# A change to a kernel

A Trainium2 kernel in raw Bass. Each change is traced through the code before it is run; then its result is given, and at the end why.

## The inputs

From the reference program:

~~~python
D_MODEL = 1024
BATCH = 1
SEQ = 1024
DEPTH = 1
DEC_BATCH = 8
DEC_SEQ = 16
PAST_LEN = 1024
CHUNK = 64
A_PAST_CHUNKS = 8
A_BAND = A_PAST_CHUNKS + 1
A_REACH = A_PAST_CHUNKS * CHUNK
N_HEADS_A = 8
HEAD_DIM_A = 64
WIDTH_A = N_HEADS_A * HEAD_DIM_A
REL_CLIP = 128
N_HEADS_B = 4
HEAD_DIM_B = 128
WIDTH_B = N_HEADS_B * HEAD_DIM_B
CONV_W = 4
B_CONV_DIM = 3 * WIDTH_B
N_HEADS_X = 4
HEAD_DIM_X = D_MODEL // N_HEADS_X
N_MEM = 256
D_FF = 2816
EPS = 1e-6
OFF_A = 0
OFF_B = OFF_A + 3 * WIDTH_A
OFF_Z = OFF_B + B_CONV_DIM
OFF_BETA = OFF_Z + WIDTH_B
OFF_DECAY = OFF_BETA + N_HEADS_B
OFF_GATE = OFF_DECAY + N_HEADS_B
N_IN = OFF_GATE + 2 * D_MODEL
kernel_name = 'hybrid_stream_band_attn_gated_delta_step'
~~~

The reference program's inputs, by name, type and shape:

~~~text
x_prompt: float32 [1, 1024, 1024]
x_sample: float32 [8, 16, 1024]
cache_a_k: float32 [1, 8, 512, 8, 64]
cache_a_v: float32 [1, 8, 512, 8, 64]
state_b_conv: float32 [1, 8, 3, 1536]
state_b_s: float32 [1, 8, 4, 128, 128]
cache_mem_k: float32 [1, 8, 256, 4, 256]
cache_mem_v: float32 [1, 8, 256, 4, 256]
mem_prompt: float32 [1, 256, 1024]
ffn1_norm: float32 [1, 1024]
ffn1_w_gate: float32 [1, 1024, 2816]
ffn1_w_up: float32 [1, 1024, 2816]
ffn1_w_down: float32 [1, 2816, 1024]
mix_norm: float32 [1, 1024]
w_in: float32 [1, 1024, 5640]
a_rel_bias: float32 [1, 8, 257]
b_conv_w: float32 [1, 4, 1536]
b_a_log: float32 [1, 4]
b_dt_bias: float32 [1, 4]
b_out_norm: float32 [1, 128]
w_branch_a: float32 [1, 512, 1024]
w_branch_b: float32 [1, 512, 1024]
w_mix_out: float32 [1, 1024, 1024]
xattn_norm: float32 [1, 1024]
mem_norm: float32 [1, 1024]
xattn_wq: float32 [1, 1024, 1024]
xattn_wk: float32 [1, 1024, 1024]
xattn_wv: float32 [1, 1024, 1024]
xattn_wo: float32 [1, 1024, 1024]
ffn2_norm: float32 [1, 1024]
ffn2_w_gate: float32 [1, 1024, 2816]
ffn2_w_up: float32 [1, 1024, 2816]
ffn2_w_down: float32 [1, 2816, 1024]
final_norm: float32 [1024]
~~~

## The kernel

This version passes the check below. Parts that the changes do not touch are left out, as marked.

~~~python
from contextlib import ExitStack
import numpy as np
import concourse.bass as bass
from concourse import mybir
F32 = mybir.dt.float32
F32R = mybir.dt.float32r
ALU = mybir.AluOpType
ACT = mybir.ActivationFunctionType
AX_X = mybir.AxisListType.X
P = 128
D = 1024
KD = D // P
SEQ = 1024
DB, DS = 8, 16
T = SEQ + DB * DS
# ... lines 16 to 19 left out
HA, DHA, REACH, REL = 8, 64, 512, 128
HB, DHB, CW = 4, 128, 4
HX, DHX, NMEM = 4, 256, 256
WIN = REACH + P
# ... lines 24 to 29 left out
RING = 3
# ... lines 31 to 33 left out
        self.sem = ctx.enter_context(nc.semaphore(name))
        self.base = 0
    def at(self, k):
        return self.base + k
# ... lines 38 to 42 left out
    same = sharing(j, turn)
    at = same.index(j)
# ... lines 45 to 72 left out
def split_units(pool, k, turns, jobs, norm=None):
    turn = len(jobs)
    def one(i, j):
        s, same = slot(j, turn), sharing(j, turn)
# ... lines 77 to 79 left out
        pool.wait_ge(k.raw_landed[s].sem, k.raw_landed[s].at(16 * len(same) * i + 16 * (same.index(j) + 1)))
# ... lines 81 to 107 left out
        for i, (wh, wl, xh, xl) in enumerate(tiles):
# ... lines 109 to 118 left out
class Filler:
    PIECES = 3 * KD
    def __init__(self, main, units, plan, ahead=0):
        self.main, self.units, self.plan, self.ahead = main, units, plan, ahead
        self.count = 3 * units
        assert sum(plan) == self.count * self.PIECES, sum(plan)
    def jobs(self):
        return tuple(3 * (u + 1) for u in range(self.main + self.units))
    def products(self, k, pe, i, place, xh, xl):
        turn, per_turn = self.main + self.units, 3 * (self.main + self.units)
        first = sum(self.plan[:place])
        for m in range(first, first + self.plan[place]):
            g, r = 3 * self.main + m // self.PIECES, m % self.PIECES
            u, n, part, c = g // 3, g % 3, r // KD, r % KD
            if r == 0:
                if n == 0:
                    pe.wait_ge(k.unit_split.sem, k.unit_split.at(turn * i + (turn * self.ahead + u + 1)))
                pe.wait_ge(k.evacuated.sem, k.evacuated.at(per_turn * i + (per_turn * self.ahead + g + 1)))
            w = (k.w_lo if part == 2 else k.w_hi)[slot(u, turn)]
            mm = pe.matmul(k.ps[g % 2][:, 0:THIRD], w[:, c * P:(c + 1) * P],
                           (xl if part == 1 else xh)[:, c, n * THIRD:(n + 1) * THIRD], start=(r == 0),
                           stop=(r == self.PIECES - 1))
            if r == self.PIECES - 1:
                mm.then_inc(k.dense_done.sem, 1)
    def finished(self, place, places=1):
        a = sum(self.plan[:place])
        b = sum(self.plan[:place + places])
        return [3 * self.main + g for g in range(self.count) if a < (g + 1) * self.PIECES <= b]
def ffn_phase(nc, k, name, norm, x, xh, xl, work, bias_rows=None):
# ... lines 148 to 153 left out
    with nc.Block() as block:
# ... lines 155 to 218 left out
        def _(dve):
# ... lines 220 to 223 left out
            with dve.Fori(0, turns) as i:
                for c in range(2):
                    for n in range(3):
# ... lines 227 to 232 left out
                        dve.tensor_tensor(hid[:, j % 2, :], up, gate[:, n, :], ALU.mult).then_inc(k.hid_made.sem, 1)
# ... lines 234 to 240 left out
                for n in range(3):
                    for d in range(KD):
                        dve.wait_ge(k.dense_done.sem, k.dense_done.at(JOBS * i + (g + 1)))
                        xs = x[:, d, n * THIRD:(n + 1) * THIRD]
                        dve.scalar_tensor_tensor(out=xs, in0=k.ps[g % NPS][:, 0:THIRD], scalar=0.5, in1=xs,
                                                 op0=ALU.mult, op1=ALU.add).then_inc(k.x_added.sem, 1)
# ... lines 247 to 261 left out
class Norm:
# ... lines 263 to 267 left out
        self.rinv = nc.alloc_sbuf_tensor_at(name + "_rinv", [P, 2, cols], F32,
                                            offset=work + 8 * KD * cols if rinv_at is None else rinv_at)
# ... lines 270 to 286 left out
    def root(self, act, n):
# ... lines 288 to 295 left out
        act.activation(r, r, ACT.Exp, scale=-0.5).then_inc(s.nrinv.sem, 1)
# ... lines 297 to 309 left out
    def upper(self, act, n):
        s = self.s
        for h in range(2):
            c = slice(4 * h, 4 * h + 4)
            act.wait_ge(s.nscaled.sem, s.nscaled.at(2 * n + h + 1))
            act.activation(self.hi[:, c, self.cols(n)], self.tmp[:, n % 2, c, :], ACT.Copy).then_inc(s.nhi.sem, 1)
# ... lines 316 to 333 left out
    def vector(self, dve, both=False):
# ... lines 335 to 372 left out
class Core:
    def __init__(self, nc, ctx):
        self.nc, self.ctx, self.tokens, self.next_unit = nc, ctx, [], 0
        self.turn_sizes, self.phase, self.ahead, self.split_ahead = (2 * KD, 6, 7, 4, KD, KD, 2, KD, 6), 0, 0, False
        at = (nc.sbuf_base + 63) // 64 * 64
        self.ones = nc.alloc_sbuf_tensor_at("ones", [P, P], F32, offset=at)
        self.ident = nc.alloc_sbuf_tensor_at("ident", [P, P], F32, offset=at + 512)
# ... lines 380 to 389 left out
        self.psum = ctx.enter_context(nc.psum_tensor("psum", [P, 8, 512], F32))
        self.ps = [self.psum[:, b, :] for b in range(8)]
# ... lines 392 to 400 left out
        self.loaded = self.counter("loaded")
        self.table_loaded, self.rows_made = self.counter("table_loaded"), self.counter("rows_made")
        self.rows_stored = self.counter("rows_stored")
        self.v_turned, self.vn_ready = self.counter("v_turned"), self.counter("vn_ready")
        self.qbd_zero, self.qbd_ready, self.masked = self.counter("qbd_zero"), self.counter("qbd_ready"), self.counter("masked")
        self.scored, self.biased, self.maxed = self.counter("scored"), self.counter("biased"), self.counter("maxed")
        self.exped, self.inverted, self.normed = self.counter("exped"), self.counter("inverted"), self.counter("normed")
# ... lines 408 to 413 stand in the diff
        self.merged, self.gated = self.counter("merged", 2), self.counter("gated")
        self.squared = self.counter("squared")
        self.lned = self.counter("lned")
        self.sq_summed = self.counter("sq_summed")
        self.rooted = self.counter("rooted")
# ... lines 419 to 474 left out
    def counter(self, name, tokens=0):
        s = Counter(self.nc, self.ctx, name)
        if tokens:
            self.tokens.append((s, tokens))
        return s
class BiasRows:
    def __init__(self, nc, k, work):
        self.k, self.far = k, NBIAS - (2 * REL + 1)
        self.rows = nc.alloc_sbuf_tensor_at("bias_rows", [P, HA, NBIAS], F32, offset=work)
# ... lines 484 to 486 left out
    def spread(self, dve):
        dve.wait_ge(self.k.table_loaded.sem, self.k.table_loaded.at(16))
        dve.tensor_copy(self.rows[:, :, 0:self.far], self.rows[:, :, self.far:self.far + 1]
                        .to_broadcast([P, HA, self.far])).then_inc(self.k.rows_made.sem, 1)
    def store(self, act):
        act.wait_ge(self.k.rows_made.sem, self.k.rows_made.at(1))
        act.dma_start(self.k.bias_dram[:, 0:HA * NBIAS], self.rows[:].rearrange("p h m -> p (h m)"))\
# ... lines 494 to 496 left out
def attention_phase(nc, k, make_norm, decay, xh, xl, x, x_to, work):
    at = [work]
    def sb(name, shape):
        t = nc.alloc_sbuf_tensor_at(name, shape, F32, offset=at[0])
# ... lines 501 to 507 stand in the diff
    bias, bias_s = sb("a_bias", [P, 2, WIN]), sb("a_bias_s", [P, REACH + DS])
    nmax, rsum, rinv = sb("a_nmax", [P, 2]), sb("a_rsum", [P, 2]), sb("a_rinv", [P, 2])
    decay.rows = q
    norm = make_norm(at[0])
# ... lines 512 to 528 stand in the diff
            decay.load(sp)
            def store_x():
                for c in range(KD):
                    sp.dma_start(x_to[c], x[:, c, :]).then_inc(k.loaded.sem, 16)
            load_units(sp, k, k.next_unit, PAIRS, 7, then=store_x)
        @block.gpsimd
        def _(pool):
# ... lines 536 to 597 stand in the diff
                for u in range(3):
                    pe.wait_ge(k.unit_split.sem, k.unit_split.at(7 * i + (u + 1)))
                    for n in range(3):
                        g = 3 * u + n
                        pe.wait_ge(k.evacuated.sem, k.evacuated.at(DONE * i + max(g + 1, 2)))
                        tiles = [(k.w_hi[u][:, c * P:(c + 1) * P], k.w_lo[u][:, c * P:(c + 1) * P],
                                  xh[:, c, :], xl[:, c, :]) for c in range(KD)]
                        product(pe, k.ps[g % ND][:, 0:THIRD], tiles, n * THIRD, (n + 1) * THIRD)\
                            .then_inc(k.dense_done.sem, 1)
                pe.wait_ge(k.evacuated.sem, k.evacuated.at(DONE * i + (9 + ND)))
                for t in range(8):
                    mm = pe.transpose(psT[:, t * P:(t + 1) * P], vt[:, t * P:(t + 1) * P], k.ident[:, :])
                mm.then_inc(k.v_turned.sem, 1)
                for b in range(DB):
# ... lines 612 to 630 stand in the diff
            def evacuate(i, g):
                act.wait_ge(k.dense_done.sem, k.dense_done.at(DONE * i + (g + 1)))
                u, n = g // 3 - 3, g % 3
                row, src = stash[:, u % 2, :], k.ps[g % ND]
                if n == 0:
                    act.wait_ge(k.kv_slot[u % 2].sem, k.kv_slot[u % 2].at(32 * i + (16 * (u // 2) + 32)))
                if u == 3:
                    act.activation(row[:, n * THIRD:(n + 1) * THIRD], src[:, 0:THIRD], ACT.Copy)\
                        .then_inc(k.evacuated.sem, 1)
                elif n < 2:
                    act.activation(row[:, CW - 1 + n * THIRD:CW - 1 + (n + 1) * THIRD], src[:, 0:THIRD], ACT.Copy)\
                        .then_inc(k.evacuated.sem, 1)
                else:
                    act.activation(row[:, CW - 1 + 2 * THIRD:PADP], src[:, 0:THIRD - P], ACT.Copy)
# ... lines 645 to 647 left out
                if n == 2:
                    act.wait_ge(k.evacuated.sem, k.evacuated.at(DONE * i + (g + 1 + ND)))
# ... lines 650 to 653 left out
            with act.Fori(0, PAIRS) as i:
                act.wait_ge(k.valued.sem, k.valued.at(STEPS * i + 1))
                loads = []
                for h in range(2):
                    loads.append((bias[:, h, :], shifted[2 * i + h][:, 0:WIN]))
                    for b in range(4):
                        r = 32 * b + 16 * h
                        loads.append((bias_s[r:r + 16, :], shifted[2 * i + h][0:16, 0:REACH + DS]))
                for dst, src in loads:
                    act.dma_start(dst, src).then_inc(k.a_loaded.sem, 16)
                for g in range(9):
                    if g == 3:
                        act.wait_ge(k.kv_stored.sem, k.kv_stored.at(32 * i + 32))
                    act.wait_ge(k.dense_done.sem, k.dense_done.at(DONE * i + (g + 1)))
                    dst = (q, kt, vt)[g // 3][:, (g % 3) * THIRD:(g % 3 + 1) * THIRD]
                    act.activation(dst, k.ps[g % ND][:, 0:THIRD], ACT.Copy,
                                   scale=DHA ** -0.5 if g < 3 else 1.0).then_inc(k.evacuated.sem, 1)
                    if g == 5:
# ... lines 672 to 730 stand in the diff
            act.wait_ge(k.ya_stored.sem, k.ya_stored.at(16 * PAIRS + 16))
            act.wait_ge(k.kv_stored.sem, k.kv_stored.at(32 * PAIRS + 32))
            for b in range(2):
                act.wait_ge(k.kv_slot[b].sem, k.kv_slot[b].at(32 * PAIRS + 32))
        @block.vector
        def _(dve):
            decay.split_weights(dve)
            norm.vector(dve)
# ... lines 739 to 746 stand in the diff
                for h in range(2):
# ... lines 748 to 789 stand in the diff
    decay.done()
# ... lines 791 to 798 stand in the diff
def delta_constants():
    j, i = np.arange(P)[:, None], np.arange(P)[None, :]
    same = j // DS == i // DS
    out = [j <= i, (j <= i) & same, np.where(j <= i, 0, NEG), np.where((j <= i) & same, 0, NEG), same]
    for level in range(7):
        half = 1 << level
        out.append((i // (2 * half) == j // (2 * half)) & (i % (2 * half) >= half) & (j % (2 * half) < half))
    streams = (j // DS) == np.arange(DB)[None, :]
# ... lines 807 to 810 left out
class Decay:
    def __init__(self, nc, k):
        NM = 12
        at = [SBUF_END - 4 * (NM * P + DB) - 3 * 4 * KD * 8 - 32 * 3 - 736 - 3 * 160]
        def sb(name, shape, dt=F32):
            t = nc.alloc_sbuf_tensor_at(name, shape, dt, offset=at[0])
            at[0] += (4 * int(np.prod(shape[1:])) + 31) // 32 * 32
            return t
# ... lines 819 to 828 left out
        self.per = sb("b_per", [P, HB, 5, NT_TILES])
        self.t1, self.t2, self.t3 = (sb(n, [P, HB, NT_TILES]) for n in ("b_t1", "b_t2", "b_t3"))
        self.banks, self.raw, self.sums = (k.ps[7], k.ps[2], k.ps[3]), k.ps[7][:, 400:], k.ps[3]
    def load(self, sp):
        k = self.k
        for dst, src in ((self.consts[:], k.b_consts), (self.w8[:], k.w_beta_decay),
                         (self.rate[:], k.a_log.partition_broadcast(P)), (self.dtb[:], k.dt_bias.partition_broadcast(P)),
                         (self.gn[:], k.b_gain)):
            sp.dma_start(dst, src).then_inc(k.b_loaded.sem, 16)
    def products(self, pe, norm, xh, xl):
        k = self.k
        pe.wait_ge(k.pre_split.sem, k.pre_split.at(2))
        for n in range(3):
            for h in range(2):
                pe.wait_ge(norm.s.nsplit[h].sem, norm.s.nsplit[h].at(n + 1))
            tiles = [(self.w8h[:, c, :], self.w8l[:, c, :], xh[:, c, :], xl[:, c, :]) for c in range(KD)]
            product(pe, self.banks[n][0:8, 0:THIRD], tiles, n * THIRD, (n + 1) * THIRD).then_inc(k.pre_third.sem, 1)
        pe.wait_ge(k.pre_copied.sem, k.pre_copied.at(3))
        for t in range(NT_TILES):
            mm = pe.transpose(self.raw[:, 8 * t:8 * t + 8], self.rows[0:8, t * P:(t + 1) * P], k.ident[0:8, 0:8])
        mm.then_inc(k.pre_pe.sem, 1)
# ... lines 850 to 852 left out
        for dst, m16, m in ((0, self.upto16, self.upto), (64, self.same16, k.ones[:, :])):
# ... lines 854 to 856 left out
    def scalar_before(self, act):
        k, t2, t3 = self.k, self.t2, self.t3
        act.wait_ge(k.b_loaded.sem, k.b_loaded.at(80))
        act.activation(self.rate[:, :], self.rate[:, :], ACT.Exp).then_inc(k.pre_act.sem, 1)
        act.wait_ge(k.pre.sem, k.pre.at(1))
        act.activation(t2[:], t2[:], ACT.Exp).then_inc(k.pre_act.sem, 1)
        act.wait_ge(k.pre.sem, k.pre.at(4))
        act.activation(t3[:], t3[:], ACT.Exp).then_inc(k.pre_act.sem, 1)
        act.wait_ge(k.pre_act.sem, k.pre_act.at(3))
        act.activation(t3[:], t3[:], ACT.Ln, bias=1.0).then_inc(k.pre_act.sem, 1)
    def scalar_behind(self, act):
        k, t2, t3 = self.k, self.t2, self.t3
        act.wait_ge(k.pre.sem, k.pre.at(10))
        act.activation(t2[:], t2[:], ACT.Exp).then_inc(k.pre_act.sem, 1)
        act.wait_ge(k.pre_act.sem, k.pre_act.at(5))
        act.wait_ge(k.pre.sem, k.pre.at(12))
        act.activation(self.per[:, :, 2, :], t3[:], ACT.Exp).then_inc(k.pre_act.sem, 1)
# ... lines 874 to 887 left out
    def vector_before(self, dve):
# ... lines 889 to 891 left out
        dve.tensor_scalar(t2[:], self.both(0), -1.0, None, ALU.mult).then_inc(k.pre.sem, 1)
# ... lines 893 to 895 left out
        dve.tensor_scalar(t3[:], t1[:], -1.0, None, ALU.mult).then_inc(k.pre.sem, 1)
# ... lines 897 to 899 left out
        dve.tensor_scalar(t2[:], t2[:], 1.0, None, ALU.add).then_inc(k.pre.sem, 1)
        dve.wait_ge(k.pre.sem, k.pre.at(5))
        dve.reciprocal(self.per[:, :, 0, :], t2[:]).then_inc(k.pre.sem, 1)
# ... lines 903 to 906 left out
        dve.scalar_tensor_tensor(out=t1[:], in0=t1[:], scalar=-1.0, in1=self.rate[:, :].unsqueeze(2).to_broadcast(wide),
                                 op0=ALU.mult, op1=ALU.mult).then_inc(k.pre.sem, 1)
    def vector_behind(self, dve):
        k, t1, t2, t3, per = self.k, self.t1, self.t2, self.t3, self.per
# ... lines 911 to 916 left out
        dve.tensor_scalar(per[:, :, 3, 8:9], gc1, -1.0, None, ALU.mult).then_inc(k.pre.sem, 1)
        dve.wait_ge(k.pre.sem, k.pre.at(11))
        dve.tensor_tensor(t3[:, :, 0:8], gl8, per[:, :, 3, 0:8], ALU.add)
        dve.tensor_tensor(t3[:, :, 8:9], gl1, per[:, :, 3, 8:9], ALU.add).then_inc(k.pre.sem, 1)
# ... lines 921 to 932 left out
def delta_phase(nc, k, decay, xh, xl, work):
    at = [work]
    def sb(name, shape, dt=F32):
        t = nc.alloc_sbuf_tensor_at(name, shape, dt, offset=at[0])
        at[0] += (4 * int(np.prod(shape[1:])) + 31) // 32 * 32
        return t
# ... lines 939 to 941 left out
    level_mask, streams, gn, per = decay.level_mask, decay.streams, decay.gn, decay.per
# ... lines 943 to 958 left out
    S = sb("b_S", [P, 2, P])
# ... lines 960 to 969 left out
    ND = 2
# ... lines 971 to 976 left out
    filler = Filler(0, 4, plan)
# ... lines 978 to 985 left out
    with nc.Block() as block:
        @block.sync
        def _(sp):
            def projections(i):
                if not isinstance(i, int):
                    sp.wait_ge(k.wu_done.sem, k.wu_done.at(3 * i))
                for dst, src in ((cst[:], k.conv_state[i]), (cw[:], k.conv_w[i])):
                    sp.dma_start(dst, src).then_inc(k.conv_loaded.sem, 16)
# ... lines 994 to 1128 left out
        def _(act):
            def evacuate(i, place):
                evacuate_these(i, filler.finished(place))
            def evacuate_these(i, products):
                for g in products:
# ... lines 1134 to 1136 left out
                    act.activation(stash[:, b, :], k.ps[g % ND][:, 0:THIRD], ACT.Copy).then_inc(k.evacuated.sem, 1)
                    act.wait_ge(k.evacuated.sem, k.evacuated.at(12 * i + (g + 1 + ND)))
                    act.dma_start(k.gate_dram[4 * i + g // 3][:, third(g % 3)], stash[:, b, :])\
                        .then_inc(k.kv_slot[b].sem, 16)
            with act.Fori(0, HB) as i:
# ... lines 1142 to 1159 left out
                def square(r, src):
                    if r >= 2:
                        act.wait_ge(k.sq_summed.sem, k.sq_summed.at(9 * i + (r - 1)))
                    act.activation(sq[:, r % 2, :], src, ACT.Square).then_inc(k.squared.sem, 1)
                def root(r, scale):
# ... lines 1165 to 1173 left out
                    act.activation(rr[:, r % 2, :], rr[:, r % 2, :], ACT.Exp, scale=-0.5).then_inc(k.rooted.sem, 1)
# ... lines 1175 to 1182 left out
                for g in range(3):
                    act.wait_ge(k.rows_spread.sem, k.rows_spread.at(3 * i + (g + 1)))
                    act.activation(eg[:, third(g)], k.ps[2][:, 0:THIRD], ACT.Exp).then_inc(k.eg_ready.sem, 1)
                    act.wait_ge(k.dt_args.sem, k.dt_args.at(3 * i + (g + 1)))
                    act.activation(DT[:, third(g)], DT[:, third(g)], ACT.Exp).then_inc(k.dt_ready.sem, 1)
# ... lines 1188 to 1191 left out
                for g in range(3):
                    act.wait_ge(k.y_turned.sem, k.y_turned.at(3 * i + (g + 1)))
                    act.activation(X[:, third(g)], k.ps[2 + g][:, 0:THIRD], ACT.Copy).then_inc(k.x_started.sem, 1)
                for r in range(LV):
# ... lines 1196 to 1198 left out
                    act.activation(P1[:, third(r % 3)], bank(2, r)[:, 0:THIRD], ACT.Copy).then_inc(k.p1_ready.sem, 1)
# ... lines 1200 to 1202 left out
                for g in range(3):
                    act.wait_ge(k.wu_done.sem, k.wu_done.at(3 * i + (g + 1)))
                    act.activation(wT[:, third(g)], k.ps[2][:, 0:THIRD], ACT.Copy).then_inc(k.w_ready.sem, 1)
# ... lines 1206 to 1234 left out
        def _(dve):
            dve.memset(wz, 0.0)
            def convolution(i, ahead):
# ... lines 1238 to 1247 left out
                def tap(c, j):
                    pp, ss = pad[:, c, 0:PADP], pad[:, c, PADP:].rearrange("p (b c) -> p b c", c=PADS)
                    out = before_silu[c]
                    yp, ys = out[:, 0:SEQ], out[:, SEQ:T].rearrange("p (b c) -> p b c", c=DS)
# ... lines 1252 to 1501 left out
    for c, src in sources:
# ... lines 1503 to 1521 left out
def merge_phase(nc, k, sources, yh, yl, hi, lo, work, stage):
# ... lines 1523 to 1526 left out
    st = [nc.alloc_sbuf_tensor_at(f"e_st{b}", [P, KD, THIRD], F32, offset=at + RING * 4 * T) for b, at in enumerate(stage)]
# ... lines 1528 to 1605 left out
def residual_phase(nc, k, x, xh, xl, sources=None, work=None, x_from=None):
    order = job_order(KD)
    if sources:
        st = [nc.alloc_sbuf_tensor_at(f"r_st{b}", [P, KD, THIRD], F32, offset=work + 4 * KD * THIRD * b) for b in range(2)]
# ... lines 1610 to 1663 left out
def cross_phase(nc, k, make_norm, xh, xl, room1, room2):
    at = {1: room1, 2: room2}
    def sb(name, room, shape):
        t = nc.alloc_sbuf_tensor_at(name, shape, F32, offset=at[room])
        at[room] += (4 * int(np.prod(shape[1:])) + 31) // 32 * 32
        return t
# ... lines 1670 to 1674 left out
    sc, pt = sb("x_sc", 1, [P, 2, NMEM]), sb("x_pt", 1, [P, 2, 2, P])
    oc = sb("x_o", 2, [P, 2, 2, P])
    nmax, rsum, rinv = (sb(n, 2, [P, 2]) for n in ("x_nmax", "x_rsum", "x_rinv"))
    STEPS = 9
    filler = Filler(0, 2, [32] + [8] * 8 + [0, 8] + [4] * 8 + [8], ahead=1)
# ... lines 1680 to 1682 left out
    with nc.Block() as block:
# ... lines 1684 to 1690 left out
        def _(pe):
            def scores(i, s):
                pe.wait_ge(k.score_read.sem, k.score_read.at(STEPS * i + (s + 1)))
                o = bank(2, s)
                if s < 8:
                    for c in range(2):
                        mm = pe.matmul(o[:, 0:NMEM], q[:, c, s * P:(s + 1) * P], mk[:, c, :], start=(c == 0),
                                       stop=(c == 1))
                else:
                    for b in range(DB):
                        r = 32 * (b // 2)
                        for c in range(2):
                            mm = pe.matmul(o[r:r + 32, 0:NMEM], qz[:, c, b, :], sk[:, c, b, :],
                                           start=(b % 2 == 0 and c == 0), stop=(b % 2 == 1 and c == 1),
                                           tile_position=(0, r))
                mm.then_inc(k.scored.sem, 1)
            def turn_probs(i, s):
                pe.wait_ge(k.normed.sem, k.normed.at(STEPS * i + (s + 1)))
                if s >= 2:
                    pe.wait_ge(k.pt_ready.sem, k.pt_ready.at(STEPS * i + (s - 1)))
                for j in range(2):
                    mm = pe.transpose(bank(4, s)[:, j * P:(j + 1) * P], sc[:, s % 2, j * P:(j + 1) * P], k.ident[:, :])
                mm.then_inc(k.turned.sem, 1)
            def values(i, s, fill):
# ... lines 1715 to 1770 left out
        def _(act):
            def evacuate(i, g, ahead):
                act.wait_ge(k.dense_done.sem, k.dense_done.at(6 * i + (6 * ahead + g + 1)))
                act.activation(qn[:, g // 3, g % 3 * THIRD:(g % 3 + 1) * THIRD], k.ps[g % 2][:, 0:THIRD], ACT.Copy,
                               scale=DHX ** -0.5).then_inc(k.evacuated.sem, 1)
# ... lines 1776 to 1780 left out
            def turn(i, fill):
# ... lines 1782 to 1792 left out
                def exps(s):
                    act.wait_ge(k.maxed.sem, k.maxed.at(STEPS * i + (s + 1)))
                    if s >= 2:
                        act.wait_ge(k.turned.sem, k.turned.at(STEPS * i + (s - 1)))
                    b = s % 2
                    act.activation(sc[:, b, :], bank(2, s)[:, 0:NMEM], ACT.Exp, bias=nmax[:, b:b + 1],
                                   accum_out=rsum[:, b:b + 1]).then_inc(k.score_read.sem, 1)
                def copy_turned(s):
                    act.wait_ge(k.turned.sem, k.turned.at(STEPS * i + (s + 1)))
                    if s >= 2:
                        act.wait_ge(k.valued.sem, k.valued.at(STEPS * i + (s - 1 + 1)))
                    act.activation(pt[:, s % 2].rearrange("p j c -> p (j c)"), bank(4, s)[:, 0:NMEM], ACT.Copy)\
                        .then_inc(k.pt_ready.sem, 1)
                def copy_o(s):
                    b = s % 2
                    act.wait_ge(k.valued.sem, k.valued.at(STEPS * i + (s + 1 + 1)))
                    act.wait_ge(k.kv_slot[b].sem, k.kv_slot[b].at(16 * (5 - b) * i + (16 * (s // 2) + 32)))
                    act.activation(oc[:, b], bank(6, s)[:, 0:2 * P].rearrange("p (c t) -> p c t", c=2), ACT.Copy)\
                        .then_inc(k.o_read.sem, 1)
                    act.wait_ge(k.o_read.sem, k.o_read.at(STEPS * i + (s + 1)))
                    act.dma_start(k.o_dram[bass.ds(2 * i, 2), :, s * P:(s + 1) * P].rearrange("c p t -> p c t"), oc[:, b])\
                        .then_inc(k.kv_slot[b].sem, 16)
# ... lines 1815 to 1834 left out
        def _(dve):
# ... lines 1836 to 1838 left out
            with dve.Fori(0, HX) as i:
# ... lines 1840 to 1850 left out
                def logits(s):
                    dve.wait_ge(k.scored.sem, k.scored.at(STEPS * i + (s + 1)))
                    if s >= 2:
                        dve.wait_ge(k.score_read.sem, k.score_read.at(STEPS * i + (s - 1 + 2)))
                    dve.tensor_reduce(nmax[:, s % 2:s % 2 + 1], bank(2, s)[:, 0:NMEM], AX_X, ALU.max, negate=True)\
                        .then_inc(k.maxed.sem, 1)
                def normalise(s):
                    b = s % 2
                    dve.wait_ge(k.score_read.sem, k.score_read.at(STEPS * i + (s + 1 + 2)))
                    dve.reciprocal(rinv[:, b:b + 1], rsum[:, b:b + 1]).then_inc(k.inverted.sem, 1)
                    dve.wait_ge(k.inverted.sem, k.inverted.at(STEPS * i + (s + 1)))
                    dve.tensor_scalar(sc[:, b, :], sc[:, b, :], rinv[:, b:b + 1], None, ALU.mult)\
                        .then_inc(k.normed.sem, 1)
# ... lines 1864 to 1971 left out
def kernel(**inputs):
# ... lines 1973 to 2013 left out
    yp, ys = frames(r["y_out"])
# ... lines 2015 to 2024 left out
~~~

## The check

Each version is built for the chip and then run in the instruction-level simulator with its race detector on. The run must end, and the outputs must be finite and agree with the reference within bounds. A version can fail by a data race, a semaphore race, a deadlock, NaN or inf, wrong values, a read of memory that it has not written, or a refusal by the build. The simulator fills memory that was never written with NaN and refuses most reads of bytes that still belong to an earlier tile.

## Change 1, to the kernel above

~~~diff
--- before.py
+++ after.py
@@ -408,6 +408,8 @@
         self.turned, self.pt_ready = self.counter("turned"), self.counter("pt_ready")
         self.valued, self.o_read = self.counter("valued", 1), self.counter("o_read")
         self.a_loaded, self.kv_stored = self.counter("a_loaded"), self.counter("kv_stored", 32)
+        self.cache_loaded, self.vns_clear = self.counter("cache_loaded"), self.counter("vns_clear")
+        self.ys_turned, self.bank_left = self.counter("ys_turned"), self.counter("bank_left")
         self.ya_stored = self.counter("ya_stored", 16)
         self.kv_slot = [self.counter(f"slot_stored{b}", 32) for b in range(2)]
         self.score_read = self.counter("score_read", 2)
@@ -501,7 +503,7 @@
         at[0] += (4 * int(np.prod(shape[1:])) + 31) // 32 * 32
         return t
     kc, vc = sb("a_kc", [P, DB, REACH]), sb("a_vc", [P, DB, 4, P])
-    vns = sb("a_vns", [DS, DB, P])
+    vns = sb("a_vns", [P, DB, P])
     at[0] = work + 4 * KD * T
     q, kt, vt = sb("a_q", [P, T]), sb("a_k", [P, T]), sb("a_v", [P, T])
     qbd = sb("a_qbd", [P, DB, 32])
@@ -512,17 +514,22 @@
     vn = sb("a_vn", [P, 8, P])
     sc, pt = sb("a_sc", [P, 2, WIN]), sb("a_pt", [P, 2, 5, P])
     ya = sb("a_y", [P, T])
-    PAIRS, STEPS, ND = HA // 2, 18, 2
+    PAIRS, ND = HA // 2, 2
     stash = sb("a_stash", [P, 2, PADDED])
-    filler = Filler(3, 4, [14] * 16 + [8] * 2 + [5] * 8 + [8])
+    ys = bias_s[:, 0:2 * P]
+    TILES = (0, 1, 2, 3, None, 4, 5, 6, 7)
+    STEPS, SAMPLE, FULL = len(TILES), TILES.index(None), 4
+    filler = Filler(3, 4, [14, 8, 18, 8, 20, 8, 22, 8] + [26, 8] * 5 + [12])
     DONE = 9 + filler.count
-    psS, psT = k.psum[:, 3:5, :].rearrange("p b c -> p (b c)"), k.psum[:, 5:7, :].rearrange("p b c -> p (b c)")
-    obank = (7, 2)
+    flat = k.psum.rearrange("p b c -> p (b c)")
+    psS, psT, psO = flat[:, 2 * 512:5 * 512], flat[:, 5 * 512:7 * 512], k.ps[7]
     shifted = k.bias_dram_flat[P - 1:P - 1 + P * (k.bias_pitch - 1)].rearrange("(q m) -> q m", q=P)[:, 0:HA * NBIAS]\
         .rearrange("q (h m) -> h q m", h=HA)
     def window(t):
         n = min(5, t + 1)
         return t + 1 - n, n
+    def keys_of(s):
+        return 4 if TILES[s] is None else window(TILES[s])[1]
     with nc.Block() as block:
         @block.sync
         def _(sp):
@@ -536,62 +543,83 @@
             split_units(pool, k, PAIRS, filler.jobs(), norm)
         @block.tensor
         def _(pe):
+            def tile_scores(s, h, col, a, b):
+                t = TILES[s]
+                k0 = window(t)[0]
+                hp = slice(64 * h, 64 * h + 64)
+                return pe.matmul(psS[:, col:col + (b - a) * P], q[hp, t * P:(t + 1) * P],
+                                 kt[hp, (k0 + a) * P:(k0 + b) * P], start=True, stop=True)
+            def stream_scores(g):
+                for b in range(4):
+                    st = 4 * g + b
+                    rows = slice(32 * b, 32 * b + 32)
+                    pe.matmul(psS[rows, 1024 * g:1024 * g + REACH], qbd[:, st, :], kc[:, st, :], start=True, stop=True,
+                              tile_position=(0, 32 * b))
+                for b in range(4):
+                    st = 4 * g + b
+                    rows = slice(32 * b, 32 * b + 32)
+                    new = 512 if g == 0 else 1024 - DS
+                    mm = pe.matmul(psS[rows, new:new + DS], qbd[:, st, :],
+                                   kt[:, SEQ + DS * st:SEQ + DS * (st + 1)], start=True, stop=True,
+                                   tile_position=(0, 32 * b))
+                return mm
             def scores(i, s):
                 if s >= 1:
-                    pe.wait_ge(k.biased.sem, k.biased.at(STEPS * i + s))
-                if s < 16:
-                    t, h = s // 2, s % 2
-                    k0, n = window(t)
-                    hp = slice(64 * h, 64 * h + 64)
-                    for a, b in ((0, min(4, n)), (4, n)):
-                        if b > a:
-                            mm = pe.matmul(psS[:, a * P:b * P], q[hp, t * P:(t + 1) * P],
-                                           kt[hp, (k0 + a) * P:(k0 + b) * P], start=True, stop=True)
-                    mm.then_inc(k.scored.sem, 1)
+                    pe.wait_ge(k.biased.sem, k.biased.at(2 * STEPS * i + 2 * s))
+                if s == SAMPLE:
+                    pe.wait_ge(k.cache_loaded.sem, k.cache_loaded.at(32 * i + 32))
+                    pe.wait_ge(k.qbd_ready.sem, k.qbd_ready.at(2 * i + 2))
+                    stream_scores(0)
+                    stream_scores(1).then_inc(k.scored.sem, 1)
                     return
-                for b in range(4):
-                    st = 4 * (s - 16) + b
-                    pe.matmul(psS[32 * b:32 * b + 32, 0:REACH], qbd[:, st, :], kc[:, st, :], start=True, stop=True,
-                              tile_position=(0, 32 * b))
-                    mm = pe.matmul(psS[32 * b:32 * b + 32, REACH:REACH + DS], qbd[:, st, :],
-                                   kt[:, SEQ + DS * st:SEQ + DS * (st + 1)], start=True, stop=True,
-                                   tile_position=(0, 32 * b))
-                mm.then_inc(k.scored.sem, 1)
-            def turn_probs(i, s):
-                pe.wait_ge(k.normed.sem, k.normed.at(STEPS * i + (s + 1)))
-                if s >= 1:
-                    pe.wait_ge(k.pt_ready.sem, k.pt_ready.at(STEPS * i + s))
-                b = s % 2
-                n = window(s // 2)[1] if s < 16 else 4
-                for j in range(n):
-                    mm = pe.transpose(psT[:, j * P:(j + 1) * P], sc[:, b, j * P:(j + 1) * P], k.ident[:, :])
-                if s >= 16:
-                    mm = pe.transpose(psT[0:DS, 4 * P:5 * P], sc[:, b, REACH:REACH + DS], k.ident[:, :])
+                n = keys_of(s)
+                tile_scores(s, 0, 0, 0, min(4, n))
+                if n < 5:
+                    tile_scores(s, 1, 1024, 0, n).then_inc(k.scored.sem, 1)
+                    return
+                tile_scores(s, 1, 1024, 1, 5)
+                tile_scores(s, 0, 512, 4, 5).then_inc(k.bank_left.sem, 1)
+            def last_scores(i, s):
+                if s != SAMPLE and keys_of(s) == 5:
+                    pe.wait_ge(k.bank_left.sem, k.bank_left.at(FULL * i + TILES[s] - 3))
+                    tile_scores(s, 1, 896, 0, 1).then_inc(k.scored.sem, 1)
+            def turn_probs(i, s, h):
+                pe.wait_ge(k.normed.sem, k.normed.at(2 * STEPS * i + 2 * s + h + 1))
+                if s + h >= 1:
+                    pe.wait_ge(k.pt_ready.sem, k.pt_ready.at(2 * STEPS * i + 2 * s + h))
+                for j in range(keys_of(s)):
+                    mm = pe.transpose(psT[:, j * P:(j + 1) * P], sc[:, h, j * P:(j + 1) * P], k.ident[:, :])
+                if s == SAMPLE:
+                    mm = pe.transpose(psT[0:DS, 4 * P:5 * P], sc[:, h, REACH:REACH + DS], k.ident[:, :])
                 mm.then_inc(k.turned.sem, 1)
             def values(i, s):
-                pe.wait_ge(k.pt_ready.sem, k.pt_ready.at(STEPS * i + (s + 1)))
-                o = k.ps[obank[(s // 2) % 2 if s < 16 else s % 2]]
-                b = s % 2
-                if s < 16:
-                    t, h = s // 2, s % 2
-                    k0, n = window(t)
-                    if h == 0 and t >= 2:
-                        pe.wait_ge(k.o_read.sem, k.o_read.at(10 * i + (t - 1)))
-                    for j in range(n):
-                        mm = pe.matmul(o[64 * h:64 * h + 64, 0:P], vn[:, k0 + j, 64 * h:64 * h + 64], pt[:, b, j, :],
-                                       start=(j == 0), stop=(j == n - 1), tile_position=(0, 64 * h))
+                pe.wait_ge(k.pt_ready.sem, k.pt_ready.at(2 * STEPS * i + 2 * s + 2))
+                if s == SAMPLE:
+                    for g in range(2):
+                        for j in range(5):
+                            for c in range(4):
+                                st = 4 * g + c
+                                mm = pe.matmul(psT[32 * c:32 * c + 32, g * P:(g + 1) * P],
+                                               pt[:, g, j, 32 * c:32 * c + 32],
+                                               vc[:, st, j, :] if j < 4 else vns[:, st, :],
+                                               start=(j == 0), stop=(j == 4), tile_position=(0, 32 * c))
                     mm.then_inc(k.valued.sem, 1)
                     return
-                pe.wait_ge(k.o_read.sem, k.o_read.at(10 * i + (8 + (s - 16) - 1)))
-                for c in range(4):
-                    st = 4 * (s - 16) + c
-                    out = o[:, 32 * c:32 * c + 32]
-                    for j in range(4):
-                        pe.matmul(out, vc[:, st, j, :], pt[:, b, j, 32 * c:32 * c + 32], start=(j == 0), stop=False)
-                    mm = pe.matmul(out, vns[0:DS, st, :], pt[0:DS, b, 4, 32 * c:32 * c + 32], start=False, stop=True)
-                    if c == 3:
-                        mm.then_inc(k.valued.sem, 1)
-                    filler.products(k, pe, i, 18 + 4 * (s - 16) + c, xh, xl)
+                t = TILES[s]
+                k0, n = window(t)
+                if t >= 1:
+                    pe.wait_ge(k.o_read.sem, k.o_read.at(10 * i + (t if t < 4 else t + 2)))
+                o = psO[:, 0:P]
+                for j in range(n):
+                    for h in range(2):
+                        mm = pe.matmul(o[64 * h:64 * h + 64, :], vn[:, k0 + j, 64 * h:64 * h + 64], pt[:, h, j, :],
+                                       start=(j == 0), stop=(j == n - 1), tile_position=(0, 64 * h))
+                mm.then_inc(k.valued.sem, 1)
+            def turn_streams(i):
+                pe.wait_ge(k.o_read.sem, k.o_read.at(10 * i + 5))
+                for g in range(2):
+                    mm = pe.transpose(psO[:, g * P:(g + 1) * P], ys[:, g * P:(g + 1) * P], k.ident[:, :])
+                mm.then_inc(k.ys_turned.sem, 1)
             norm.tensor(pe)
             decay.products(pe, norm, xh, xl)
             with pe.Fori(0, PAIRS) as i:
@@ -612,19 +640,19 @@
                     mm = pe.transpose(psS[0:DS, b * P:(b + 1) * P], vt[:, SEQ + DS * b:SEQ + DS * (b + 1)], k.ident[:, :])
                 mm.then_inc(k.v_turned.sem, 1)
                 pe.wait_ge(k.vn_ready.sem, k.vn_ready.at(2 * i + 2))
-                for s in range(STEPS + 2):
-                    if s == 16:
-                        pe.wait_ge(k.a_loaded.sem, k.a_loaded.at(192 * i + 192))
-                        pe.wait_ge(k.qbd_ready.sem, k.qbd_ready.at(2 * i + 2))
-                    if s < STEPS:
-                        scores(i, s)
-                    if s >= 2:
-                        values(i, s - 2)
-                    if s < STEPS:
-                        filler.products(k, pe, i, s, xh, xl)
-                    if 1 <= s <= STEPS:
-                        turn_probs(i, s - 1)
-                filler.products(k, pe, i, 26, xh, xl)
+                for s in range(STEPS):
+                    scores(i, s)
+                    if s >= 1:
+                        values(i, s - 1)
+                    last_scores(i, s)
+                    filler.products(k, pe, i, 2 * s, xh, xl)
+                    if s == SAMPLE + 1:
+                        turn_streams(i)
+                    turn_probs(i, s, 0)
+                    filler.products(k, pe, i, 2 * s + 1, xh, xl)
+                    turn_probs(i, s, 1)
+                filler.products(k, pe, i, 2 * STEPS, xh, xl)
+                values(i, STEPS - 1)
             decay.block_sums(pe)
         @block.scalar
         def _(act):
@@ -672,59 +700,67 @@
                         act.wait_ge(norm.s.nscaled.sem, norm.s.nscaled.at(2 * norm.nb))
                         act.wait_ge(k.loaded.sem, k.loaded.at(16 * KD))
                         for dst, src in ((kc[:], k.k_cache[i]), (vc[:], k.v_cache[i])):
-                            act.dma_start(dst, src).then_inc(k.a_loaded.sem, 16)
+                            act.dma_start(dst, src).then_inc(k.cache_loaded.sem, 16)
                 act.wait_ge(k.evacuated.sem, k.evacuated.at(DONE * i + (9 + ND)))
                 act.dma_start(k.a_k_out[i], kt[:, :]).then_inc(k.kv_stored.sem, 16)
                 act.dma_start(k.a_v_out[i], vt[:, :]).then_inc(k.kv_stored.sem, 16)
                 act.wait_ge(k.v_turned.sem, k.v_turned.at(2 * i + 1))
-                act.activation(vn[:].rearrange("p t c -> p (t c)"), psT[:, :], ACT.Copy).then_inc(k.vn_ready.sem, 1)
+                act.activation(vn[:].rearrange("p t c -> p (t c)"), psT[:, 0:8 * P], ACT.Copy).then_inc(k.vn_ready.sem, 1)
                 act.wait_ge(k.v_turned.sem, k.v_turned.at(2 * i + 2))
-                act.activation(vns[:].rearrange("p t c -> p (t c)"), psS[0:DS, :], ACT.Copy).then_inc(k.vn_ready.sem, 1)
-                def exps(s):
-                    act.wait_ge(k.maxed.sem, k.maxed.at(STEPS * i + (s + 1)))
-                    n = window(s // 2)[1] * P if s < 16 else REACH + DS
-                    b = s % 2
-                    act.activation(sc[:, b, 0:n], sc[:, b, 0:n], ACT.Exp, bias=nmax[:, b:b + 1],
-                                   accum_out=rsum[:, b:b + 1]).then_inc(k.exped.sem, 1)
-                def copy_turned(s):
-                    act.wait_ge(k.turned.sem, k.turned.at(STEPS * i + (s + 1)))
-                    if s >= 2:
-                        act.wait_ge(k.valued.sem, k.valued.at(STEPS * i + (s - 1 + 1)))
-                    n = window(s // 2)[1] if s < 16 else 4
-                    b = s % 2
-                    if s >= 16:
-                        act.activation(pt[0:DS, b, 4, :], psT[0:DS, 4 * P:5 * P], ACT.Copy)
-                    act.activation(pt[:, b, 0:n, :].rearrange("p t c -> p (t c)"), psT[:, 0:n * P], ACT.Copy)\
+                act.wait_ge(k.vns_clear.sem, k.vns_clear.at(1))
+                act.activation(vns[0:DS].rearrange("p t c -> p (t c)"), psS[0:DS, 0:8 * P], ACT.Copy)\
+                    .then_inc(k.vn_ready.sem, 1)
+                def exps(s, h):
+                    act.wait_ge(k.maxed.sem, k.maxed.at(2 * STEPS * i + 2 * s + h + 1))
+                    n = keys_of(s) * P if s != SAMPLE else REACH + DS
+                    act.activation(sc[:, h, 0:n], sc[:, h, 0:n], ACT.Exp, bias=nmax[:, h:h + 1],
+                                   accum_out=rsum[:, h:h + 1]).then_inc(k.exped.sem, 1)
+                def copy_turned(s, h):
+                    act.wait_ge(k.turned.sem, k.turned.at(2 * STEPS * i + 2 * s + h + 1))
+                    if s >= 1:
+                        act.wait_ge(k.valued.sem, k.valued.at(STEPS * i + (s + 1)))
+                    n = keys_of(s)
+                    if s == SAMPLE:
+                        act.activation(pt[0:DS, h, 4, :], psT[0:DS, 4 * P:5 * P], ACT.Copy)
+                    act.activation(pt[:, h, 0:n, :].rearrange("p t c -> p (t c)"), psT[:, 0:n * P], ACT.Copy)\
                         .then_inc(k.pt_ready.sem, 1)
                 def copy_o(s):
                     act.wait_ge(k.valued.sem, k.valued.at(STEPS * i + (s + 1 + 1)))
-                    if s == 1:
+                    if s == 0:
                         act.wait_ge(k.ya_stored.sem, k.ya_stored.at(16 * i + 16))
-                    if s < 16:
-                        t = s // 2
-                        act.activation(ya[:, t * P:(t + 1) * P], k.ps[obank[t % 2]][:, 0:P], ACT.Copy)\
-                            .then_inc(k.o_read.sem, 1)
+                    if s == SAMPLE:
+                        act.wait_ge(k.biased.sem, k.biased.at(2 * STEPS * i + 2 * SAMPLE + 2))
+                        act.activation(ys, psT[:, 0:2 * P], ACT.Copy).then_inc(k.o_read.sem, 1)
                         return
-                    o = k.ps[obank[s % 2]]
-                    for h in range(2):
-                        hp = slice(64 * h, 64 * h + 64)
-                        c0 = SEQ + 64 * (s - 16)
-                        a = act.activation(ya[hp, c0:c0 + 64].rearrange("p (b c) -> p b c", c=16),
-                                           o[hp, 0:P].rearrange("p (b c) -> p b c", c=32)[:, :, 16 * h:16 * h + 16],
-                                           ACT.Copy)
+                    t = TILES[s]
+                    act.activation(ya[:, t * P:(t + 1) * P], psO[:, 0:P], ACT.Copy)\
+                        .then_inc(k.o_read.sem, 1)
+                def copy_streams():
+                    act.wait_ge(k.ys_turned.sem, k.ys_turned.at(i + 1))
+                    for g in range(2):
+                        for h in range(2):
+                            hp = slice(64 * h, 64 * h + 64)
+                            c0 = SEQ + 64 * g
+                            a = act.activation(ya[hp, c0:c0 + 64].rearrange("p (b c) -> p b c", c=16),
+                                               psO[hp, g * P:(g + 1) * P].rearrange("p (b c) -> p b c", c=32)
+                                               [:, :, 16 * h:16 * h + 16], ACT.Copy)
                     a.then_inc(k.o_read.sem, 1)
-                for s in range(STEPS + 3):
+                for s in range(STEPS):
                     if s >= 1:
-                        for g in filler.finished(s - 1) if s <= STEPS else filler.finished(18 + 4 * (s - 19), 4):
-                            evacuate(i, g)
-                    if s < STEPS:
-                        exps(s)
-                    if 1 <= s <= STEPS:
-                        copy_turned(s - 1)
-                    if s >= 3 and ((s - 3) % 2 == 1 or s - 3 >= 16):
-                        copy_o(s - 3)
-                for g in filler.finished(26):
+                        copy_o(s - 1)
+                    exps(s, 0)
+                    exps(s, 1)
+                    for g in filler.finished(2 * s):
+                        evacuate(i, g)
+                    if s == SAMPLE + 1:
+                        copy_streams()
+                    copy_turned(s, 0)
+                    for g in filler.finished(2 * s + 1):
+                        evacuate(i, g)
+                    copy_turned(s, 1)
+                for g in filler.finished(2 * STEPS):
                     evacuate(i, g)
+                copy_o(STEPS - 1)
                 act.wait_ge(k.o_read.sem, k.o_read.at(10 * i + 10))
                 act.dma_start(k.ya_dram[i], ya[:, :]).then_inc(k.ya_stored.sem, 16)
             decay.scalar_behind(act)
@@ -739,8 +775,11 @@
             decay.copy_rows(dve)
             decay.vector_before(dve)
             dve.wait_ge(norm.s.nsplit[1].sem, norm.s.nsplit[1].at(norm.nb))
+            dve.memset(pt[:, :, 4, :], 0.0)
             dve.memset(stash[:], 0.0).then_inc(k.stash_clear.sem, 1)
             dve.memset(qbd[:], 0.0).then_inc(k.qbd_zero.sem, 1)
+            dve.wait_ge(k.loaded.sem, k.loaded.at(16 * KD))
+            dve.memset(vns[:], 0.0).then_inc(k.vns_clear.sem, 1)
             dve.wait_ge(k.qbd_zero.sem, k.qbd_zero.at(1))
             with dve.Fori(0, PAIRS) as i:
                 dve.wait_ge(k.evacuated.sem, k.evacuated.at(DONE * i + (3 + ND)))
@@ -748,42 +787,45 @@
                     hp = slice(64 * h, 64 * h + 64)
                     dve.tensor_copy(qbd[hp, :, 16 * h:16 * h + 16], q[hp, SEQ:T].rearrange("p (b c) -> p b c", c=DS))\
                         .then_inc(k.qbd_ready.sem, 1)
-                dve.wait_ge(k.a_loaded.sem, k.a_loaded.at(192 * i + 192))
+                dve.wait_ge(k.a_loaded.sem, k.a_loaded.at(160 * i + 160))
                 for h in range(2):
                     dve.memset(bias[0:64, h, WIN - 64:WIN], NEG)
                     m = dve.memset(bias[64:P, h, 0:64], NEG)
                 m.then_inc(k.masked.sem, 1)
                 dve.wait_ge(k.masked.sem, k.masked.at(i + 1))
-                def logits(s):
-                    dve.wait_ge(k.scored.sem, k.scored.at(STEPS * i + (s + 1)))
-                    if s >= 2:
-                        dve.wait_ge(k.turned.sem, k.turned.at(STEPS * i + (s - 1)))
-                    b = s % 2
-                    if s < 16:
-                        n = window(s // 2)[1] * P
-                        add = bias[:, s % 2, WIN - n:WIN]
+                def logits(s, h):
+                    dve.wait_ge(k.scored.sem, k.scored.at(STEPS * i + s + 1))
+                    if s >= 1:
+                        dve.wait_ge(k.turned.sem, k.turned.at(2 * STEPS * i + 2 * (s - 1) + h + 1))
+                    if s != SAMPLE:
+                        n = keys_of(s) * P
+                        col = (1024 if n < WIN else 896) if h else 0
+                        add = dve.tensor_tensor(sc[:, h, 0:n], psS[:, col:col + n], bias[:, h, WIN - n:WIN], ALU.add)
                     else:
-                        n, add = REACH + DS, bias_s[:, :]
-                    dve.tensor_tensor(sc[:, b, 0:n], psS[:, 0:n], add, ALU.add).then_inc(k.biased.sem, 1)
-                    dve.wait_ge(k.biased.sem, k.biased.at(STEPS * i + (s + 1)))
-                    dve.tensor_reduce(nmax[:, b:b + 1], sc[:, b, 0:n], AX_X, ALU.max, negate=True)\
+                        n = REACH + DS
+                        new = 512 if h == 0 else 1024 - DS
+                        dve.tensor_tensor(sc[:, h, 0:REACH], psS[:, 1024 * h:1024 * h + REACH], bias_s[:, 0:REACH], ALU.add)
+                        add = dve.tensor_tensor(sc[:, h, REACH:n], psS[:, new:new + DS], bias_s[:, REACH:n], ALU.add)
+                    add.then_inc(k.biased.sem, 1)
+                    dve.wait_ge(k.biased.sem, k.biased.at(2 * STEPS * i + 2 * s + h + 1))
+                    dve.tensor_reduce(nmax[:, h:h + 1], sc[:, h, 0:n], AX_X, ALU.max, negate=True)\
                         .then_inc(k.maxed.sem, 1)
-                def normalise(s):
-                    b = s % 2
-                    n = window(s // 2)[1] * P if s < 16 else REACH + DS
-                    dve.wait_ge(k.exped.sem, k.exped.at(STEPS * i + (s + 1)))
-                    dve.reciprocal(rinv[:, b:b + 1], rsum[:, b:b + 1]).then_inc(k.inverted.sem, 1)
-                    dve.wait_ge(k.inverted.sem, k.inverted.at(STEPS * i + (s + 1)))
-                    dve.tensor_scalar(sc[:, b, 0:n], sc[:, b, 0:n], rinv[:, b:b + 1], None, ALU.mult)\
+                def normalise(s, h):
+                    n = keys_of(s) * P if s != SAMPLE else REACH + DS
+                    dve.wait_ge(k.exped.sem, k.exped.at(2 * STEPS * i + 2 * s + h + 1))
+                    dve.reciprocal(rinv[:, h:h + 1], rsum[:, h:h + 1]).then_inc(k.inverted.sem, 1)
+                    dve.wait_ge(k.inverted.sem, k.inverted.at(2 * STEPS * i + 2 * s + h + 1))
+                    dve.tensor_scalar(sc[:, h, 0:n], sc[:, h, 0:n], rinv[:, h:h + 1], None, ALU.mult)\
                         .then_inc(k.normed.sem, 1)
-                for s in range(STEPS + 1):
-                    if s < STEPS:
-                        logits(s)
-                    if s >= 1:
-                        normalise(s - 1)
+                for s in range(STEPS):
+                    logits(s, 0)
+                    logits(s, 1)
+                    normalise(s, 0)
+                    normalise(s, 1)
             decay.vector_behind(dve)
     units_done(k, PAIRS, 7)
     k.qbd_zero.base += 1
+    k.vns_clear.base += 1
     k.stash_clear.base += 1
     k.loaded.base += 16 * KD
     norm.done()
@@ -791,8 +833,9 @@
     for b in range(2):
         k.kv_slot[b].base += 32 * PAIRS
     for s_, n in ((k.dense_done, DONE), (k.evacuated, DONE), (k.v_turned, 2), (k.vn_ready, 2), (k.scored, STEPS),
-                  (k.biased, STEPS), (k.maxed, STEPS), (k.exped, STEPS), (k.inverted, STEPS), (k.normed, STEPS),
-                  (k.turned, STEPS), (k.pt_ready, STEPS), (k.valued, STEPS), (k.o_read, 10), (k.a_loaded, 192),
+                  (k.biased, 2 * STEPS), (k.maxed, 2 * STEPS), (k.exped, 2 * STEPS), (k.inverted, 2 * STEPS),
+                  (k.normed, 2 * STEPS), (k.turned, 2 * STEPS), (k.pt_ready, 2 * STEPS), (k.valued, STEPS),
+                  (k.o_read, 10), (k.a_loaded, 160), (k.cache_loaded, 32), (k.ys_turned, 1), (k.bank_left, FULL),
                   (k.kv_stored, 32), (k.ya_stored, 16), (k.masked, 1), (k.qbd_ready, 2)):
         s_.base += n * PAIRS
 MASKS = ("upto", "upto16", "future", "future16", "same16")
~~~

### Trace

1. The diff, hunk by hunk.
 - Core: counters `cache_loaded`, `vns_clear`, `ys_turned`, `bank_left`.
 - `vns` goes from 16 to 128 partitions.
 - Layout: nine steps (four tiles, streams, four tiles), new filler plan, `ys` aliasing `bias_s[:, 0:256]`; `psS` = banks 2-4, `psT` = 5-6, `psO` = 7.
 - PE: both heads per step, `bank_left`, stream values transposed through `ys`; new loop order.
 - ACT: cache loads on their own semaphore, softmax per (s, h), `copy_streams`, new order.
 - DVE: memsets of `pt[:, :, 4, :]` and `vns`; `a_loaded` 160; logits/normalise per (s, h).
 - Bases: 18 per pair for most, 9 for `scored` and `valued`.

2. Constants. STEPS = 9, SAMPLE = 4. Plan: 14+8+18+8+20+8+22+8 = 106, plus 5*34 = 170, plus 12, gives 288 = 12*24, so the assertion holds. Its length is 8+10+1 = 19, places 0 to 18, which are the places PE uses (2s, 2s+1, 18) and ACT evacuates. The bias DMAs number 2*(1+4) = 10, so 160; the caches are 2, so 32. `bank_left` rises at t = 4..7, four times. `o_read`: eight tiles, one `ys` copy, one `copy_streams` = 10. All agree with the base list.

3. Space. `kc` 16384 + `vc` 16384 + `vns` 4096 = 36864 bytes; `4 * KD * T` = 4*8*1152 = 36864. `vns` ends exactly where q begins; widening its partitions adds no bytes per partition.

4. Scores columns. Tile 0 (n=1): head 0 at column 0 (bank 2), head 1 at 1024 (bank 4). Tile 4 (n=5): head 0 keys 0-3 at 0..511, key 4 at 512..639; head 1 keys 1-4 at 1024..1535, key 0 at 896..1023. `logits` reads 0..639 and 896..1535, contiguous and in key order. No matmul crosses a bank.
 Could the heads' row tiles, partitions 0-63 and 64-127, collide in bank 3? The Trainium skill's PSUM page forbids different row tiles writing one bank × quadrant together. Head 0's write there carries `.then_inc(k.bank_left.sem, 1)`, and `last_scores` waits `FULL * i + TILES[s] - 3`: 1 at t=4, 4 at t=7. They are serialized.
 Streams: group 0 uses 0..511 and 512..527, group 1 uses 1024..1535 and 1008..1023. All have K=128 and differ only in column tile, and each is a single `start=True, stop=True` product. The DVE reads match.

5. Reuse of `psS`. `scores(i, s)` waits `biased` 18i+2s, both logits of the previous step. At s=0 PE has waited `vn_ready` 2i+2, so ACT's read of the vns transposes (banks 2 and 3) is over. At the next pair those transposes follow `values(i, 8)`, which needed `pt_ready` 18i+18, hence the last logits. Bank 2 is also a decay bank: `decay.products` waits `pre_copied` 3 before the pair loop, so those thirds have been copied.

6. `psT`. `turn_probs` waits `pt_ready` 18i+2s+h, the preceding copy. Stream values take columns 0..255 at PE step 5, after `pt_ready` 10. Could `turn_probs(5, 0)` overwrite them before ACT reads? `turn_streams`, placed before it, waits `o_read` 10i+5. Increments 1-4 are tiles 0-3 and the fifth is `act.activation(ys, psT[:, 0:2 * P]...)`. That closes it.
 Accumulation: for each g the four c groups are in different quadrants; group 1's start at j=0 comes after group 0's j=4 has stopped. Clearing the bits leaves finished data.

7. `psO`. Tile t=1 waits 1, t=3 waits 3, t=4 waits 6 (after `copy_streams`), t=7 waits 9. The stream transposes follow five. Tile 0 has no `o_read` wait: can it overwrite the previous pair's tile 7? It waits `pt_ready` 18i+2, made by ACT after ACT waited `o_read` 10(i-1)+10. Ordered. Decay's raw area in bank 7 is read by DVE in `vector_before`, ahead of the logits on which tile 0 depends.

8. `ys` over `bias_s`. ACT writes it after `biased` 18i+10, which covers both sample logits. The next DMA into `bias_s` waits `valued` 9(i+1)+1. With one initial token this means all nine values of pair i, the last of which PE issues behind `turn_streams`; PE matmuls complete in program order per the TensorE page. No overwrite.

9. Stream meaning. `pt[:, g, j, 32c:32c+32]` as stationary gives rows = 32 queries of stream 4g+c, columns = 128 dims. After transpose, column 32b+16h+token holds head h; `copy_streams` takes partitions of head h and that slice into 1024+64g+16b. Correct.

10. Unwritten rows: j=4 now contracts 128 rows, but each pair only writes rows 0..15 of `vns` and of `pt[.., 4, ..]`. Do rows 16..127 carry NaN? `vns` is memset whole, and ACT writes `vns[0:DS]` only after `vns_clear` 1. `pt[:, :, 4, :]` is memset; in later pairs it holds tile 7's finite probabilities, multiplied by zero. The sum is finite and right.
 Does the `vns` memset hit x still being stored? It waits `loaded` 16*KD, as the cache loads do, and stands after the `nsplit[1]` wait. The `pt` memset is under the same `nsplit[1]` wait as the stash memset; the lines incrementing `nsplit` are left out.

11. Softmax buffers. `logits(s, h)` waits `turned` for (s-1, h) before rewriting `sc[:, h]`: s=5, h=1 waits 18i+10. The DVE read-after-writes wait on `biased` and `inverted` with 18i+2s+h+1. In the sample the second add carries the increment, with the first ahead on the FIFO queue. `copy_turned` at s waits `valued` 9i+s+1, so values s-1 are done before `pt` changes.

12. Cycle check at step s. PE: scores, values(s-1), last scores, filler 2s, turn h0, filler 2s+1, turn h1. ACT: `copy_o(s-1)`, both exps, evacuate 2s, copy h0, evacuate 2s+1, copy h1. DVE: both logits, both normalises. `scored` comes before filler, so exps never wait on a blocked filler; evacuation 2s precedes the copy that needs turn h0. At s=5 ACT's `copy_streams` comes after evacuation 10 and PE's `turn_streams` after filler 10. At the end PE runs place 18 before `values(8)`, as ACT evacuates 18 before `copy_o(8)`. The new DVE wait on `loaded` delays DVE, yet ACT waits for the same stores at g=5, with no shown path needing DVE in between. No cycle appears.

13. Cache reads: PE waits `cache_loaded` 32i+32 before the streams; `vc` is read later still. The next load is at g=5 after ACT's `valued` wait. The bases include `vns_clear`, `ys_turned` and `bank_left`.

14. A spelling point: `k.psum.rearrange` is called without an index, where the old lines sliced first. Whether the handle supports it is not shown, and so remains a small build risk.

15. Weighing: no fault is established. The riskiest new access is the stream output borrowing `psT`, closed by the `o_read` 10i+5 wait in `turn_streams`; next is bank 3 shared by two row tiles, closed by `bank_left`. The forecast is a pass, with residual risk in step 14 and the unseen `nsplit` lines.

Verdict before the run: it passes the check (chance of passing: 83 in 100).

### Result

The version passed the check. It also gave the right result on a Trainium2 chip.

## Why change 1 passed

A near version failed with a data race:

~~~text
PsumBankConflict: PSUM bank conflict (core 0): PE WRITE(psum) and the earlier PE WRITE(psum) both use PSUM bank 3, partitions 0-31, and nothing orders them: the earlier instruction is PE instruction #5754 and engine PE is only synchronized with PE instructions through #5751. PSUM collision: two Tensor Engine matmuls from different row tiles (stationary operands at SBUF partitions 0 and 64, tiling mode 64x128) write the same PSUM bank quadrant (partitions 0-127 and 0-127) without ordering. The PE array runs different row tiles of one tiling mode concurrently; on trn2 this is NRT error 1004 (PSUM_COLLISION) at 4 or more fp32 columns per matmul and silently wrong sums at 1-2 columns.
[cut]
~~~

From that version to this one (the hunks that bear on the fault; 2 others are left out):

~~~diff
--- before.py
+++ after.py
@@ -519,5 +519,5 @@
     ys = bias_s[:, 0:2 * P]
     TILES = (0, 1, 2, 3, None, 4, 5, 6, 7)
-    STEPS, SAMPLE = len(TILES), TILES.index(None)
+    STEPS, SAMPLE, FULL = len(TILES), TILES.index(None), 4
     filler = Filler(3, 4, [14, 8, 18, 8, 20, 8, 22, 8] + [26, 8] * 5 + [12])
     DONE = 9 + filler.count
@@ -579,7 +579,8 @@
                     return
                 tile_scores(s, 1, 1024, 1, 5)
-                tile_scores(s, 0, 512, 4, 5)
-            def last_scores(s):
+                tile_scores(s, 0, 512, 4, 5).then_inc(k.bank_left.sem, 1)
+            def last_scores(i, s):
                 if s != SAMPLE and keys_of(s) == 5:
+                    pe.wait_ge(k.bank_left.sem, k.bank_left.at(FULL * i + TILES[s] - 3))
                     tile_scores(s, 1, 896, 0, 1).then_inc(k.scored.sem, 1)
             def turn_probs(i, s, h):
@@ -835,5 +836,5 @@
                   (k.biased, 2 * STEPS), (k.maxed, 2 * STEPS), (k.exped, 2 * STEPS), (k.inverted, 2 * STEPS),
                   (k.normed, 2 * STEPS), (k.turned, 2 * STEPS), (k.pt_ready, 2 * STEPS), (k.valued, STEPS),
-                  (k.o_read, 10), (k.a_loaded, 160), (k.cache_loaded, 32), (k.ys_turned, 1),
+                  (k.o_read, 10), (k.a_loaded, 160), (k.cache_loaded, 32), (k.ys_turned, 1), (k.bank_left, FULL),
                   (k.kv_stored, 32), (k.ya_stored, 16), (k.masked, 1), (k.qbd_ready, 2)):
         s_.base += n * PAIRS
~~~

The place most likely to break is bank 3 in a five-key tile. Head 0 puts its key 4 at `psS` columns 512..639 with stationary rows 0-63, and head 1 puts its key 0 at 896..1023 with rows 64-127. These are two row tiles, one bank, all four quadrants.

The Trainium skill's PSUM page says different row tiles may not access one bank at the same time, and that software must synchronize them. The message applies the same rule.

The near version issued both matmuls on PE with nothing waiting on the first. Its message names bank 3, row tiles at partitions 0 and 64, mode 64x128 and an unordered earlier PE write. It gives no source lines; the pair is likely `tile_scores(s, 0, 512, 4, 5)` and `tile_scores(s, 1, 896, 0, 1)`. `values(i, s - 1)` lies between them, but its waits concern earlier work and do not show that head 0's write has completed.

Here the first matmul carries `.then_inc(k.bank_left.sem, 1)`, and `last_scores` waits for `FULL * i + TILES[s] - 3`: 1, 2, 3, 4 for tiles 4 to 7. FULL = 4 in the base list matches the four increments per pair. Before the change, each step scored one head and waited on `biased`, which kept the row tiles apart.

The trace in hindsight. The forecast was right. Step 4 decided it: it found the two row tiles in bank 3 and closed them with `bank_left`, the line whose absence made the near version fail. No step's conclusion is false, but step 10 is wrong to say that each pair only writes rows 0..15 of `pt[.., 4, ..]`: `copy_turned` for tiles 4 to 7 writes all 128 rows, as the step's own remark on tile 7 implies. Recounted: the plan sums to 288 over 19 places, `vns` ends at 36864 bytes, `o_read` rises ten times per pair, and the stream transposes wait for 10i+5.

Step 14's doubt about `k.psum.rearrange` is settled, since the version built and ran. Step 10 left the `nsplit` increments open because those lines are left out; the pass shows no race on that memset. Step 15 ranked the `psT` reuse above bank 3, although the near run failed at bank 3.

To carry over. When a change scores two heads from different stationary row halves in one step, check every PSUM bank quadrant that both write: order the second matmul behind the first, for example by a wait on a semaphore the first increments or by an explicit drain, since TensorE queue order does not separate row tiles of one tiling mode.
